# A change to a kernel

A Trainium2 kernel in Tile. Each change is traced through the code before it is run; then its result is given, and at the end why.

## The inputs

From the reference program:

~~~python
D_MODEL = 1024
BATCH = 1
SEQ = 512
DEPTH = 2
D_PLE = 256
HEAD_DIM = 64
N_HEADS_SGU = 4
N_HEADS_RET = 6
N_HEADS_FOX = 6
W_SGU = N_HEADS_SGU * HEAD_DIM
W_RET = N_HEADS_RET * HEAD_DIM
W_FOX = N_HEADS_FOX * HEAD_DIM
D_MIX = W_SGU + W_RET + W_FOX
CHUNK = 128
D_FF = 4 * D_MODEL
CONV_WIDTH = 3
ROPE_BASE = 10000.0
RMS_EPS = 1e-6
IN_SPLIT_SIZES = (W_SGU, W_SGU, W_RET, W_RET, W_RET, W_RET, W_FOX, W_FOX, W_FOX, N_HEADS_FOX)
N_IN = sum(IN_SPLIT_SIZES)
IN_SPLIT_POINTS = tuple(int(v) for v in np.cumsum(IN_SPLIT_SIZES)[:-1])
kernel_name = "hymba_style_sgu_retention_fox_block"
_drawn_inputs = setup_inputs
def setup_inputs(seed: int = 0) -> dict:
    key = jax.random.key(seed)
    ks = jax.random.split(key, 24)
    f32 = jnp.float32
    def nrm(k, shape, scale):
        return jax.random.normal(k, shape, f32) * scale
    def gain(k, shape):
        return 1.0 + 0.05 * jax.random.normal(k, shape, f32)
    return {
        "x": nrm(ks[0], (BATCH, SEQ, D_MODEL), 1.0),
        "p": nrm(ks[1], (DEPTH, BATCH, SEQ, D_PLE), 1.0),
        "positions": jnp.broadcast_to(jnp.arange(SEQ, dtype=jnp.int32)[None, :], (BATCH, SEQ)),
        "mix_pre_g": gain(ks[2], (DEPTH, D_MODEL)),
        "w_in": nrm(ks[3], (DEPTH, D_MODEL, N_IN), D_MODEL ** -0.5),
        "sgu_v_g": gain(ks[4], (DEPTH, N_HEADS_SGU, HEAD_DIM)),
        "sgu_w": nrm(ks[5], (DEPTH, N_HEADS_SGU, CHUNK, CHUNK), CHUNK ** -0.5),
        "sgu_b": 1.0 + 0.01 * jax.random.normal(ks[6], (DEPTH, N_HEADS_SGU, CHUNK), f32),
        "fox_b_f": 3.0 + 0.5 * jax.random.normal(ks[7], (DEPTH, N_HEADS_FOX), f32),
        "w_o": nrm(ks[8], (DEPTH, D_MIX, D_MODEL), D_MIX ** -0.5),
        "mix_post_g": gain(ks[9], (DEPTH, D_MODEL)),
        "ffn_pre_g": gain(ks[10], (DEPTH, D_MODEL)),
        "w_gate": nrm(ks[11], (DEPTH, D_MODEL, D_FF), D_MODEL ** -0.5),
        "w_up": nrm(ks[12], (DEPTH, D_MODEL, D_FF), D_MODEL ** -0.5),
        "conv_w": nrm(ks[13], (DEPTH, CONV_WIDTH, D_FF), CONV_WIDTH ** -0.5),
        "conv_b": nrm(ks[14], (DEPTH, D_FF), 0.01),
        "w_down": nrm(ks[15], (DEPTH, D_FF, D_MODEL), D_FF ** -0.5),
        "ffn_post_g": gain(ks[16], (DEPTH, D_MODEL)),
        "ple_pre_g": gain(ks[17], (DEPTH, D_MODEL)),
        "w_ple_gate": nrm(ks[18], (DEPTH, D_MODEL, D_MODEL), D_MODEL ** -0.5),
        "w_ple_proj": nrm(ks[19], (DEPTH, D_PLE, D_MODEL), D_PLE ** -0.5),
        "ple_post_g": gain(ks[20], (DEPTH, D_MODEL)),
    }
def setup_inputs(seed=0):
    import zlib
    import numpy as np
    out = dict(_drawn_inputs(seed))
    spreads = {}
    factors = {'sgu_v_g': 94.059, 'sgu_b': 200.0, 'conv_b': 8.0, 'ple_pre_g': 4.199, 'fox_b_f': 26.28}
    for name, (base, spread) in spreads.items():
        noise = np.random.default_rng([zlib.crc32(name.encode()), seed]).standard_normal(out[name].shape)
        drawn = base * np.exp(spread * noise) if base else spread * noise
        out[name] = __import__('jax').numpy.asarray(drawn.astype(out[name].dtype))
    for name, factor in factors.items():
        out[name] = (out[name] * factor).astype(out[name].dtype)
    return out
~~~

## The kernel

This version passes the check below. Lines that stand in the diff are not repeated here, as marked.

~~~python
# ... lines 1 to 5 stand in the diff
F32 = mybir.dt.float32
F32R = mybir.dt.float32r
BF16 = mybir.dt.bfloat16
I32 = mybir.dt.int32
AF = mybir.ActivationFunctionType
ALU = mybir.AluOpType
AX = mybir.AxisListType
P = 128
D = 1024
S = 512
NCH = 4
DEPTH = 2
KB = 8
DFF = 4096
NIN = 3206
EPS = 1e-6
# ... lines 22 to 27 stand in the diff
    left = Decimal("6.28318530717958647692528676655900576839433879875021")
    parts = []
    for k in range(4):
        m, e = math.frexp(float(left))
        q = math.floor(m * 64) / 64 if k < 3 else m
        c = float(np.float32(math.ldexp(q, e)))
        parts.append(c)
        left -= Decimal(c)
    parts.append(float(np.float32(float(left))))
    return parts
def constants():
    idx = np.arange(P, dtype=np.float64)
    lg = np.log(1.0 - 2.0 ** (-5.0 - np.arange(6, dtype=np.float64)))
    diff = idx[None, :] - idx[:, None]
    decay = np.where(diff >= 0, np.exp(lg[:, None, None] * np.maximum(diff, 0.0)), 0.0) / 8.0
    qdec = np.exp(lg[:, None] * (idx + 1.0))
    kdec = np.exp(lg[:, None] * (P - 1.0 - idx)) / 8.0
    cd = np.exp(lg * P)
    hf = np.repeat(np.arange(2), 64)
    c = {}
    c["ident"] = np.eye(P)
    c["decay"] = decay.transpose(1, 0, 2).reshape(P, 6 * P)
    c["qdec"] = np.stack([qdec[2 * p + hf] for p in range(3)], 1).reshape(P, 3 * P)
    c["kdec"] = kdec.T
    c["cd"] = np.stack([cd[2 * p + hf] for p in range(3)], 1)
    c["invf"] = (10000.0 ** (-np.arange(32, dtype=np.float64) / 32))[np.arange(P) % 32][:, None]
    c["cum"] = np.concatenate([(idx[:, None] <= idx[None, :]).astype(np.float64), np.ones((P, 384))], 1)
    c["mask"] = np.where(idx[None, :] <= idx[:, None], 0.0, -1e30)
# ... lines 56 to 82 stand in the diff
    ident = const("ident")
    invf = const("invf")
    posi = wk("posi", dt=I32)
    G.dma_start(out=posi, in_=a["positions"][0:1, :].to_broadcast([P, S]))
    mask = wk("mask", (P, P))
    G.dma_start(out=mask, in_=a["c_mask"])
    decay = const("decay")
    qdec = const("qdec")
# ... lines 91 to 102 stand in the diff
        V.tensor_copy(ang, posi)
        V.tensor_scalar(out=ang, in0=ang, scalar1=invf[:, 0:1], scalar2=None, op0=ALU.mult)
        V.tensor_scalar(out=n, in0=ang, scalar1=float(1.0 / (2.0 * np.pi)), scalar2=ROUND, op0=ALU.mult, op1=ALU.add)
        V.tensor_scalar(out=n, in0=n, scalar1=-ROUND, scalar2=None, op0=ALU.add)
        for part in two_pi_parts():
            V.scalar_tensor_tensor(out=ang, in0=n, scalar=-part, in1=ang, op0=ALU.mult, op1=ALU.add)
        V.tensor_scalar(out=ang, in0=ang, scalar1=3.1415925, scalar2=-3.1415925, op0=ALU.min, op1=ALU.max)
        A.activation(sinT, ang, AF.Sin)
        V.scalar_tensor_tensor(out=n, in0=ang, scalar=-1.0, in1=ang, op0=ALU.mult, op1=ALU.max)
        V.tensor_scalar(out=n, in0=n, scalar1=-1.0, scalar2=float(np.pi / 2), op0=ALU.mult, op1=ALU.add)
        A.activation(cosT, n, AF.Sin)
    def rstd(parts, n, width=1, eng=None):
        e = eng or V
        vh = small("vh", width)
        if len(parts) == 2:
            e.tensor_tensor(out=vh, in0=parts[0], in1=parts[1], op=ALU.add)
            src = vh
        else:
            src = parts[0]
        e.tensor_scalar(out=vh, in0=src, scalar1=0.5 / n, scalar2=0.5 * EPS, op0=ALU.mult, op1=ALU.add)
        y = small("y", width)
        yi = y.bitcast(I32)
        e.tensor_scalar(out=yi, in0=vh.bitcast(I32), scalar1=1, scalar2=None, op0=ALU.logical_shift_right)
        e.tensor_scalar(out=yi, in0=yi, scalar1=-1, scalar2=MAGIC, op0=ALU.mult, op1=ALU.add)
        t = small("t", width)
        for _ in range(3):
            if width == 1:
                e.tensor_scalar(out=t, in0=y, scalar1=y[:, 0:1], scalar2=vh[:, 0:1], op0=ALU.mult, op1=ALU.mult)
                e.tensor_scalar(out=y, in0=t, scalar1=1.5, scalar2=y[:, 0:1], op0=ALU.subtract, op1=ALU.mult)
            else:
                e.tensor_tensor(out=t, in0=y, in1=y, op=ALU.mult)
                e.tensor_tensor(out=t, in0=t, in1=vh, op=ALU.mult)
# ... lines 135 to 146 stand in the diff
        r = rstd([ss], D)
        for hf in range(2):
            cs = slice(hf * 512, hf * 512 + 512)
            h = wk("h")
            V.scalar_tensor_tensor(out=h, in0=x[:, c, cs], scalar=r[:, 0:1], in1=g[:, cs], op0=ALU.mult, op1=ALU.mult)
            ps = bank("hps")
            for k in range(4):
                T.transpose(ps[:, k * P:(k + 1) * P], h[:, k * P:(k + 1) * P], ident)
            pv = ps.rearrange("p (k t) -> p k t", k=4)
            ks, ts = slice(hf * 4, hf * 4 + 4), slice(c * P, c * P + P)
            split(hT[:, 0, ks, ts], hT[:, 1, ks, ts], pv)
    def post_chunk(c, halves, g):
        ss, fg = [], []
        for hf, src in enumerate(halves):
            s1 = small("s1", 1)
            A.activation(junk()[:, 0:512], src, AF.Square, accum_out=s1)
            f = wk("fg")
            V.tensor_tensor(out=f, in0=src, in1=g[:, hf * 512:hf * 512 + 512], op=ALU.mult)
            ss.append(s1)
            fg.append(f)
        r = rstd(ss, D)
        for hf in range(2):
# ... lines 169 to 180 stand in the diff
            split(t[:, 0, :], t[:, 1, :], raw[:, hf * 512:hf * 512 + 512])
            ts.append(t)
        return lambda k, i: ts[k // 4][:, i, (k % 4) * P:(k % 4) * P + P]
    def tm_units(w, row, col, n, nk):
        units = []
        for k in range(0, nk, 2):
# ... lines 187 to 193 stand in the diff
                units.append(t)
        return units
    def mm3(ps, l_hi, l_lo, r_hi, r_lo, first, last):
        T.matmul(ps, lhsT=l_hi, rhs=r_hi, start=first, stop=False)
        T.matmul(ps, lhsT=l_hi, rhs=r_lo, start=False, stop=False)
        T.matmul(ps, lhsT=l_lo, rhs=r_hi, start=False, stop=last)
    def tm_mm(ps, act, k, c, u, n, first, last):
        ts = slice(c * P, c * P + P)
        mm3(ps[:, 0:n], act[:, 0, k, ts], act[:, 1, k, ts], u[:, 0, 0:n], u[:, 1, 0:n], first, last)
    def fm_mm(ps, act, w, t0, t1):
        for k in range(KB):
            mm3(ps[:, t0:t1], w(k, 0), w(k, 1), act[:, 0, k, t0:t1], act[:, 1, k, t0:t1], k == 0, k == KB - 1)
    def tm_chunk_major(act, units, n, done):
        nk = len(units)
        for c in range(NCH):
            ps = bank()
            for k in range(nk):
                tm_mm(ps, act, k, c, units[k], n, k == 0, k == nk - 1)
            done(c, ps)
    def to_concat(cc, blk, o):
        ps = bank("cps")
        for c in range(NCH):
            T.transpose(ps[:, c * P:(c + 1) * P], o[:, c * P:(c + 1) * P], ident)
# ... lines 217 to 238 stand in the diff
        ps = bank("sbps")
# ... lines 240 to 246 stand in the diff
        def uv_done(c, ps):
            A.activation(au[:, c, :], ps[:, 0:256], AF.Gelu_apprx_tanh)
            A.activation(av[:, c, :], ps[:, 256:512], AF.Gelu_apprx_tanh)
        tm_chunk_major(hT, tm_units(w_in, 0, C_U, 512, KB), 512, uv_done)
        tm_chunk_major(hT, tm_units(w_in, 0, C_RV, 384, KB), 384, lambda c, ps: V.tensor_copy(rv[:, c, :], ps[:, 0:384]))
        ss = small("ss16", 16, bufs=2)
        for hf in range(2):
            sq = wk("sq")
            src = a16[:, 1536 + hf * 512:1536 + hf * 512 + 512]
            A.activation(sq, src, AF.Square)
            V.tensor_reduce(out=ss[:, hf * 8:hf * 8 + 8], in_=sq.rearrange("p (g d) -> p g d", d=64), axis=AX.X, op=ALU.add)
        r16 = rstd([ss], 64, 16)
        for c in range(NCH):
            v3 = av[:, c, :].rearrange("p (h d) -> p h d", h=4)
            V.tensor_tensor(out=v3, in0=v3, in1=r16[:, c * 4:c * 4 + 4].unsqueeze(2).to_broadcast([P, 4, 64]), op=ALU.mult)
            V.tensor_tensor(out=av[:, c, :], in0=av[:, c, :], in1=gv, op=ALU.mult)
        oa = [wk("oa") for _ in range(2)]
        for c2 in range(2):
            ps = bank("sps")
            pv = ps.rearrange("p (c h d) -> p c h d", c=2, h=4)
            for c in range(2):
                for h in range(4):
                    T.matmul(pv[:, c, h, :], lhsT=wT[:, h * P:(h + 1) * P], rhs=av[:, c2 * 2 + c, h * 64:h * 64 + 64], start=True, stop=True)
            for h in range(4):
                ov = oa[h // 2].rearrange("p (c s d) -> p c s d", c=NCH, s=2)
                V.scalar_tensor_tensor(
                    out=ov[:, c2 * 2:c2 * 2 + 2, h % 2, :], in0=pv[:, :, h, :], scalar=bT[:, h:h + 1],
                    in1=au[:, c2 * 2:c2 * 2 + 2, h * 64:h * 64 + 64], op0=ALU.add, op1=ALU.mult)
        for b in range(2):
            to_concat(cc, b, oa[b])
        tm_chunk_major(hT, tm_units(w_in, 0, C_RG, 384, KB), 384, lambda c, ps: A.activation(sg[:, c, :], ps[:, 0:384], AF.Silu))
        lf = small("lf", 24)
        lfv = lf.rearrange("p (c h) -> p c h", c=NCH)
        def fv_done(c, ps):
            A.copy(fv[:, c, :], ps[:, 0:384])
            V.tensor_tensor(out=lfv[:, c, :], in0=ps[:, 384:390], in1=fb, op=ALU.add)
        tm_chunk_major(hT, tm_units(w_in, 0, C_FV, 390, KB), 390, fv_done)
        e, z, z2, q = (small(n, 24) for n in ("e", "z", "z2", "q"))
        V.scalar_tensor_tensor(out=e, in0=lf, scalar=-1.0, in1=lf, op0=ALU.mult, op1=ALU.max)
        A.activation(e, e, AF.Exp, scale=-1.0)
        V.tensor_scalar(out=z, in0=e, scalar1=2.0, scalar2=None, op0=ALU.add)
        V.reciprocal(z, z)
        V.tensor_tensor(out=z, in0=z, in1=e, op=ALU.mult)
        V.tensor_tensor(out=z2, in0=z, in1=z, op=ALU.mult)
        V.tensor_scalar(out=q, in0=z2, scalar1=1.0 / 17, scalar2=None, op0=ALU.mult)
        for d in (15, 13, 11, 9, 7, 5, 3):
            V.scalar_tensor_tensor(out=q, in0=q, scalar=1.0 / d, in1=z2, op0=ALU.add, op1=ALU.mult)
        V.scalar_tensor_tensor(out=q, in0=q, scalar=1.0, in1=z, op0=ALU.add, op1=ALU.mult)
        V.tensor_scalar(out=lf, in0=lf, scalar1=0.0, scalar2=None, op0=ALU.min)
        V.scalar_tensor_tensor(out=lf, in0=q, scalar=-2.0, in1=lf, op0=ALU.mult, op1=ALU.add)
        if dbg:
            dbg(f"lf{l}", lf)
        ps = bank("cumps")
        for c in range(NCH):
            T.matmul(ps[0:6, c * P:512], lhsT=lfv[:, c, :], rhs=cum[:, 0:512 - c * P], start=c == 0, stop=c == NCH - 1)
        A.copy(cst[:, 0, :], ps[0:6, :])
        V.memset(cst[:, 1, :], 1.0)
        A.mul(cst[:, 2, :], ps[0:6, :], -1.0)
        def fox_proj(p):
            tiles = []
            for i, c0 in enumerate((C_FQ, C_FK)):
                w = fm_unit(w_in, c0 + p * P)
                ps = bank("fps")
                fm_mm(ps, hT, w, 0, S)
                for s in range(2):
                    t = wk("fq" if i == 0 else "fk")
                    if i == 0:
                        A.mul(t[0:64, :], ps[s * 64:s * 64 + 64, :], 0.125)
                    else:
                        A.copy(t[0:64, :], ps[s * 64:s * 64 + 64, :])
                    h = 2 * p + s
                    G.dma_start(out=t[64:66, :], in_=cst[h:h + 1, i:i + 2, :])
                    tiles.append(t)
            return tiles
        def fox_attend(p, tiles):
            o = wk("fo")
            ov = o.rearrange("p (c s d) -> p c s d", c=NCH, s=2)
            for s in range(2):
                h = 2 * p + s
                q, k = tiles[s], tiles[2 + s]
                nm, den = small("nm", 4), small("den", 4)
                ops = bank("ops")
                for c in range(NCH):
                    n = (c + 1) * P
                    ps = bank("sps")
                    T.matmul(ps[:, 0:n], lhsT=q[0:66, c * P:n], rhs=k[0:66, 0:n], start=True, stop=False)
                    T.matmul(ps[:, c * P:n], lhsT=ident_b, rhs=mask_b, start=False, stop=True)
                    V.tensor_reduce(out=nm[:, c:c + 1], in_=ps[:, 0:n], axis=AX.X, op=ALU.max, negate=True)
                    e = wk("pe")
                    A.activation(e[:, 0:n], ps[:, 0:n], AF.Exp, bias=nm[:, c:c + 1], accum_out=den[:, c:c + 1])
                    tp = bank("tps")
                    for j in range(c + 1):
                        T.transpose(tp[:, j * P:(j + 1) * P], e[:, j * P:(j + 1) * P], ident)
                    et = wk("pt")
                    (A.copy if c % 2 else V.tensor_copy)(et[:, 0:n], tp[:, 0:n])
                    for j in range(c + 1):
                        T.matmul(ops[:, c * 64:c * 64 + 64], lhsT=et[:, j * P:(j + 1) * P], rhs=fv[:, j, h * 64:h * 64 + 64], start=j == 0, stop=j == c)
                V.reciprocal(den, den)
                V.tensor_tensor(out=ov[:, :, s, :], in0=ops[:, 0:256].rearrange("p (c d) -> p c d", c=NCH), in1=den.unsqueeze(2).to_broadcast([P, NCH, 64]), op=ALU.mult)
            to_concat(cc, 5 + p, o)
        def ret_proj(p):
            res = []
            for c0 in (C_RQ, C_RK):
                w = fm_unit(w_in, c0 + p * P)
                ps = bank("rps")
                fm_mm(ps, hT, w, 0, S)
                r, m = wk("rr"), wk("rm")
                for s in (0, 64):
                    A.mul(r[s:s + 32, :], ps[s + 32:s + 64, :], -1.0)
                    A.copy(r[s + 32:s + 64, :], ps[s:s + 32, :])
                V.tensor_tensor(out=m, in0=ps, in1=cosT, op=ALU.mult)
                V.tensor_tensor(out=r, in0=r, in1=sinT, op=ALU.mult)
                V.tensor_tensor(out=m, in0=m, in1=r, op=ALU.add)
                res.append(m)
            return res
        def ret_core(p, q, k):
            inn = []
            for s in range(2):
                fs = slice(s * 64, s * 64 + 64)
                ps = bank("ips")
                for c in range(NCH):
                    T.matmul(ps[:, c * P:(c + 1) * P], lhsT=k[fs, c * P:(c + 1) * P], rhs=q[fs, c * P:(c + 1) * P], start=True, stop=True)
                t = wk("inn")
                h = 2 * p + s
                V.tensor_tensor(out=t.rearrange("p (c t) -> p c t", c=NCH), in0=ps.rearrange("p (c t) -> p c t", c=NCH),
                                in1=decay[:, h * P:(h + 1) * P].unsqueeze(1).to_broadcast([P, NCH, P]), op=ALU.mult)
                inn.append(t)
            ps = bank("kps")
            for c in range(NCH - 1):
                T.transpose(ps[:, c * P:(c + 1) * P], k[:, c * P:(c + 1) * P], ident)
            kt = wk("kt")
            for s in range(2):
                h = 2 * p + s
                kv = kt[:, 0:384].rearrange("p (c s d) -> p c s d", c=3, s=2)[:, :, s, :]
                V.tensor_scalar(out=kv, in0=ps[:, 0:384].rearrange("p (c s d) -> p c s d", c=3, s=2)[:, :, s, :], scalar1=kdec[:, h:h + 1], scalar2=None, op0=ALU.mult)
            qd = wk("qd")
            V.tensor_tensor(out=qd.rearrange("p (c t) -> p c t", c=NCH), in0=q.rearrange("p (c t) -> p c t", c=NCH),
                            in1=qdec[:, p * P:(p + 1) * P].unsqueeze(1).to_broadcast([P, NCH, P]), op=ALU.mult)
            kvp = bank("kvps")
            for c in range(NCH - 1):
                for s in range(2):
                    h = 2 * p + s
                    T.matmul(kvp[s * 64:s * 64 + 64, c * 64:c * 64 + 64], lhsT=kt[:, c * P + s * 64:c * P + s * 64 + 64], rhs=rv[:, c, h * 64:h * 64 + 64], start=True, stop=True)
            R = wk("R")
            V.tensor_copy(R[:, 0:64], kvp[:, 0:64])
            for c in (1, 2):
                V.scalar_tensor_tensor(out=R[:, c * 64:c * 64 + 64], in0=R[:, c * 64 - 64:c * 64], scalar=cd[:, p:p + 1], in1=kvp[:, c * 64:c * 64 + 64], op0=ALU.mult, op1=ALU.add)
            ops = [bank("rops") for _ in range(2)]
            for c in range(NCH):
                for s in range(2):
                    h = 2 * p + s
                    fs = slice(s * 64, s * 64 + 64)
                    dst = ops[s][:, c * 64:c * 64 + 64]
                    T.matmul(dst, lhsT=inn[s][:, c * P:(c + 1) * P], rhs=rv[:, c, h * 64:h * 64 + 64], start=True, stop=c == 0)
                    if c:
                        T.matmul(dst, lhsT=qd[fs, c * P:(c + 1) * P], rhs=R[fs, c * 64 - 64:c * 64], start=False, stop=True)
            sq = wk("rsq")
            for s in range(2):
                A.activation(sq[:, s * 256:s * 256 + 256], ops[s][:, 0:256], AF.Square)
            ss = small("ss8", 8, bufs=2)
            V.tensor_reduce(out=ss, in_=sq.rearrange("p (g d) -> p g d", d=64), axis=AX.X, op=ALU.add)
            r8 = rstd([ss], 64, 8)
            o = wk("ro")
            ov = o.rearrange("p (c s d) -> p c s d", c=NCH, s=2)
            sv = sg[:, :, p * P:(p + 1) * P].rearrange("p c (s d) -> p c s d", s=2)
            for s in range(2):
                V.tensor_tensor(out=ov[:, :, s, :], in0=ops[s][:, 0:256].rearrange("p (c d) -> p c d", c=NCH), in1=r8[:, s * 4:s * 4 + 4].unsqueeze(2).to_broadcast([P, NCH, 64]), op=ALU.mult)
            V.tensor_tensor(out=ov, in0=ov, in1=sv, op=ALU.mult)
            to_concat(cc, 2 + p, o)
        f0 = fox_proj(0)
        r0 = ret_proj(0)
        fox_attend(0, f0)
        f1 = fox_proj(1)
        ret_core(0, *r0)
        fox_attend(1, f1)
        r1 = ret_proj(1)
        f2 = fox_proj(2)
        ret_core(1, *r1)
        fox_attend(2, f2)
        r2 = ret_proj(2)
        ret_core(2, *r2)
        if dbg:
            dbg(f"cc{l}", cc.bitcast(F32))
        return cc
    def out_proj(l, cc, g, nxt):
        w = a["w_o"][l]
        order = (0, 1, 5, 6, 7, 2, 3, 4)
# ... lines 434 to 440 stand in the diff
                tm_mm(first[c], cc, k, c, u, 512, i == 0, i == KB - 1)
        def done(c, ps):
            post_chunk(c, (first[c], ps), g)
            nxt(c)
        tm_chunk_major(cc, tm_units(w, 0, 512, 512, KB), 512, done)
    def ffn(l, hT, g, nxt):
        cpar = wk("cpar")
        G.dma_start(out=cpar[0:96, 0:P], in_=a["conv_w"][l].rearrange("j (b f) -> (j b) f", f=P))
# ... lines 449 to 459 stand in the diff
                A.activation(cv, gps, AF.Identity, bias=cw[:, 3, B:B + 1], scale=cw[:, 2, B:B + 1])
                V.scalar_tensor_tensor(out=cv[:, 1:S], in0=gps[:, 0:S - 1], scalar=cw[:, 1, B:B + 1], in1=cv[:, 1:S], op0=ALU.mult, op1=ALU.add)
                V.scalar_tensor_tensor(out=cv[:, 2:S], in0=gps[:, 0:S - 2], scalar=cw[:, 0, B:B + 1], in1=cv[:, 2:S], op0=ALU.mult, op1=ALU.add)
                A.activation(cv, cv, AF.Gelu_apprx_tanh)
                V.tensor_tensor(out=cv, in0=cv, in1=ups, op=ALU.mult)
                split(act[:, 0, b, :], act[:, 1, b, :], cv)
            b = 0
            if q == 0:
                ws = []
                for b in range(2):
                    ws.append(fm_unit(a["w_gate"][l], b * P))
                    ws.append(fm_unit(a["w_up"][l], b * P))
                pss = [bank("gu") for _ in range(4)]
                for t0 in (0, 256):
                    for w, ps in zip(ws, pss):
                        fm_mm(ps, hT, w, t0, t0 + 256)
                finish(0, pss[0], pss[1])
                finish(1, pss[2], pss[3])
                b = 2
            while b < KB:
                col = (q * KB + b) * P
                w = fm_unit(a["w_gate"][l], col)
                gps = bank("gps")
                fm_mm(gps, hT, w, 0, S)
                w = fm_unit(a["w_up"][l], col)
                ups = bank("ups")
                fm_mm(ups, hT, w, 0, S)
                finish(b, gps, ups)
                b += 1
            wd = a["w_down"][l]
            for hf in range(2):
                cs = slice(hf * 512, hf * 512 + 512)
                if q == 3 and hf == 1:
                    def done(c, ps):
                        V.tensor_tensor(out=facc[:, c, 512:1024], in0=ps, in1=facc[:, c, 512:1024], op=ALU.add)
                        post_chunk(c, (facc[:, c, 0:512], facc[:, c, 512:1024]), g)
                        nxt(c)
                    tm_chunk_major(act, tm_units(wd, q * 1024, 512, 512, KB), 512, done)
                    continue
                units = tm_units(wd, q * 1024, hf * 512, 512, KB)
                banks = [bank("dn") for _ in range(NCH)]
                for k in range(KB):
                    for c in range(NCH):
                        tm_mm(banks[c], act, k, c, units[k], 512, k == 0, k == KB - 1)
                for c in range(NCH):
                    if q == 0:
                        A.copy(facc[:, c, cs], banks[c])
                    else:
                        V.tensor_tensor(out=facc[:, c, cs], in0=banks[c], in1=facc[:, c, cs], op=ALU.add)
    def ple_embed(l):
        pT = [wk("pT", (P, 512), F32R) for _ in range(4)]
        for c2 in range(2):
            pr = wk("pr")
            prv = pr.rearrange("p (c n) -> p c n", c=2)
            G.dma_start(out=prv, in_=a["p"][l, 0, c2 * 256:c2 * 256 + 256, :].rearrange("(c p) n -> p c n", p=P))
            for k in range(2):
                ps = bank("pps")
                for c in range(2):
# ... lines 518 to 524 stand in the diff
                ps = bank("eps")
                ts = slice(c * P, c * P + P)
                for k in range(2):
                    mm3(ps, pT[2 * k][:, ts], pT[2 * k + 1][:, ts], units[k][:, 0, :], units[k][:, 1, :], k == 0, k == 1)
                A.copy(e[:, c, hf * 512:hf * 512 + 512], ps)
        return e
    def ple(l, hT, e, g, nxt):
        w = a["w_ple_gate"][l]
        sums = {}
        for hf in range(2):
            cs = slice(hf * 512, hf * 512 + 512)
            def done(c, ps):
                sgm = wk("sgm")
                A.activation(sgm, ps, AF.Sigmoid)
                V.tensor_tensor(out=e[:, c, cs], in0=e[:, c, cs], in1=sgm, op=ALU.mult)
                if hf:
                    post_chunk(c, (e[:, c, 0:512], e[:, c, 512:1024]), g)
                    nxt(c)
            tm_chunk_major(hT, tm_units(w, 0, hf * 512, 512, KB), 512, done)
    ov = out[0].rearrange("(c p) d -> p c d", p=P)
    hT = new_hT()
    for c in range(NCH):
        norm_chunk(c, g_first, hT)
    rotary_tables()
    for l in range(DEPTH):
        cc = mixers(l, hT)
        g_post, g_pre = gain("mix_post_g", l), gain("ffn_pre_g", l)
        hT = new_hT()
        out_proj(l, cc, g_post, lambda c: norm_chunk(c, g_pre, hT))
        if dbg:
            dbg(f"x1_{l}", x)
        g_post, g_pre2 = gain("ffn_post_g", l), gain("ple_pre_g", l)
        hT2 = None
        holder = {}
        def after_ffn(c):
            if "h" not in holder:
                holder["h"] = new_hT()
            norm_chunk(c, g_pre2, holder["h"])
        ffn(l, hT, g_post, after_ffn)
        if dbg:
            dbg(f"x2_{l}", x)
        e = ple_embed(l)
        g_post = gain("ple_post_g", l)
        if l + 1 < DEPTH:
            g_pre3 = gain("mix_pre_g", l + 1)
            nh = {}
            def after_ple(c):
                if "h" not in nh:
                    nh["h"] = new_hT()
                norm_chunk(c, g_pre3, nh["h"])
# ... lines 575 to 588 stand in the diff
    for n, v in given.items():
# ... lines 590 to 596 stand in the diff
    return r.results[0]["out_0_dram"]
~~~

## The check

Each version is built for the chip and then run in the instruction-level simulator with its race detector on. The run must end, and the outputs must be finite and agree with the reference within bounds. A version can fail by a data race, a semaphore race, a deadlock, NaN or inf, wrong values, a read of memory that it has not written, or a refusal by the build. The simulator fills memory that was never written with NaN and refuses most reads of bytes that still belong to an earlier tile. Tile gives a tile its slot at its first write; tiles of one tag take their slots in the order in which the code first writes them, while other ready work may be reordered; a deadlock over slots is found when the kernel is built. The race detector takes semaphore waits and drains, with what follows from them, as order. Queue order serves between TensorE's matmuls and transposes, except in the row-tile case below; on another engine it does not order a compute instruction's write after an earlier compute instruction's read, whatever the distance. It also counts as data races, when nothing orders them, two engines on one PSUM bank and 32-partition quadrant, reads included; two matmuls from different row tiles of one tiling mode into one bank and quadrant; and two Pool instructions in which different Q7 cores both read or both write the same 16 partitions, the cores being counted from each operand's start partition. A wait on an engine's compute instruction covers its earlier compute instructions. Most reads of SBUF or PSUM bytes last written under another tensor's name are refused, padding included.

## Change 1, to the kernel above

~~~diff
--- before.py
+++ after.py
@@ -1,5 +1,6 @@
 from contextlib import ExitStack
 import numpy as np
+import concourse.bacc as bacc
 import concourse.bass as bass
 import concourse.tile as tile
 from concourse import mybir
@@ -22,6 +23,222 @@
 C_U, C_V, C_RQ, C_RK, C_RV, C_RG, C_FQ, C_FK, C_FV, C_FF = 0, 256, 512, 896, 1280, 1664, 2048, 2432, 2816, 3200
 MAGIC = 0x5F3759DF - (1 << 22) - (1 << 31)
 ROUND = 12582912.0
+class Plan:
+    HOP = 90
+    RATE = {"PE": 2.4, "ACT": 1.4, "DVE": 0.96, "POOL": 0.5}
+    FIXED = {"PE": 4, "ACT": 160, "DVE": 68, "POOL": 100, "SP": 60}
+    def __init__(self):
+        self.ops = []
+        self.tiles = {}
+        self.real = {}
+        self.scratch = bacc.Bacc("TRN2", target_bir_lowering=False, num_devices=1)
+    def pool(self, pool, psum=False):
+        def tile_(shape, dt, tag, name, bufs):
+            key = f"t{len(self.tiles)}"
+            self.tiles[key] = [tag, bufs, [], psum, lambda: pool.tile(shape, dt, tag=tag, name=name, bufs=bufs), dt]
+            return self.scratch.dram_tensor(key, shape, dt, kind="Internal").ap()
+        return tile_
+    def map(self, v):
+        if not isinstance(v, bass.AP) or v.tensor.name not in self.tiles:
+            return v
+        key = v.tensor.name
+        if key not in self.real:
+            self.real[key] = self.tiles[key][4]()
+        t = self.real[key]
+        if v.dtype != self.tiles[key][5]:
+            t = t.bitcast(v.dtype)
+        return bass.AP(t.tensor, v.offset, v.ap)
+    def engine(self, name, eng):
+        plan = self
+        class Engine:
+            def __getattr__(self, method):
+                def record(*args, **kw):
+                    plan.record(name, getattr(eng, method), method, args, kw)
+                return record
+        return Engine()
+    @staticmethod
+    def region(ap):
+        dims = [tuple(d) for d in ap.ap]
+        step, parts = dims[0]
+        p0, f0 = divmod(ap.offset, step) if step else (0, ap.offset)
+        runs = [(f0, f0 + 1)]
+        for st, n in reversed(dims[1:]):
+            if st == 0 or n == 1:
+                continue
+            lo, hi = runs[0]
+            if len(runs) == 1 and st <= hi - lo:
+                runs = [(lo, hi + st * (n - 1))]
+            else:
+                runs = [(a + i * st, b + i * st) for i in range(n) for a, b in runs]
+        return p0, p0 + parts, runs
+    @staticmethod
+    def overlap(a, b):
+        if a[0] >= b[1] or b[0] >= a[1]:
+            return False
+        return any(x0 < y1 and y0 < x1 for x0, x1 in a[2] for y0, y1 in b[2])
+    def record(self, engine, fn, method, args, kw):
+        i = len(self.ops)
+        outs, ins = [], []
+        first = True
+        for k, v in [(None, v) for v in args] + list(kw.items()):
+            if not isinstance(v, bass.AP):
+                continue
+            is_out = k in ("out", "accum_out") or (k is None and first)
+            if k is None:
+                first = False
+            (outs if is_out else ins).append(v)
+        deps, news, used = set(), [], []
+        for aps, write in ((ins, False), (outs, True)):
+            for ap in aps:
+                name = ap.tensor.name
+                if name not in self.tiles:
+                    continue
+                t = self.tiles[name]
+                used.append(name)
+                if not t[2]:
+                    news.append(name)
+                r = self.region(ap)
+                for j, w, q in t[2]:
+                    if (write or w) and j != i and j not in deps and self.overlap(r, q):
+                        deps.add(j)
+                t[2].append((i, write, r))
+        self.ops.append((engine, fn, args, kw, deps, news, used, self.cost(engine, method, outs, ins, kw), i))
+    def cost(self, engine, method, outs, ins, kw):
+        if "dma" in method:
+            n = 4.0
+            for d in outs[0].shape:
+                n *= d
+            return self.FIXED["SP"], n
+        n = 1
+        for d in outs[0].shape[1:]:
+            n *= d
+        if method in ("tensor_reduce",):
+            n = 1
+            for d in ins[0].shape[1:]:
+                n *= d
+        c = self.FIXED[engine]
+        if engine == "PE":
+            if method == "transpose":
+                return 108, 0
+            dt = kw["lhsT"].dtype
+            if dt == F32R:
+                return max(n, 256) / 2.4 + 2, 0
+            return n * (4 if dt == F32 else 1) / 2.4 + 4, 0
+        rate = self.RATE[engine]
+        if method == "reciprocal":
+            rate /= 8
+        if engine == "DVE" and method in ("tensor_copy",) and not self.tiles[ins[0].tensor.name][3]:
+            rate *= 2
+        return c + n / rate, 0
+    def issue(self):
+        import heapq
+        ops = self.ops
+        n = len(ops)
+        left = [0] * n
+        users = [[] for _ in range(n)]
+        for i, o in enumerate(ops):
+            left[i] = len(o[4])
+            for j in o[4]:
+                users[j].append(i)
+        uses = {}
+        for o in ops:
+            for t in set(o[6]):
+                uses[t] = uses.get(t, 0) + 1
+        fifo, slots = {}, {}
+        for o in ops:
+            for t in o[5]:
+                tag, bufs = self.tiles[t][0], self.tiles[t][1]
+                fifo.setdefault(tag, []).append(t)
+                slots.setdefault(tag, [0] * bufs)
+        head = {tag: 0 for tag in fifo}
+        ready_at = [0.0] * n
+        names = ("PE", "ACT", "DVE", "POOL", "SP")
+        free = {e: 0.0 for e in names}
+        waiting = {e: [] for e in names}
+        ready = {e: [] for e in names}
+        done_at = [0.0] * n
+        dma_free = 0.0
+        order = []
+        parked = {}
+        finish = []
+        def offer(i, now):
+            o = ops[i]
+            at = ready_at[i]
+            for t in o[5]:
+                tag = self.tiles[t][0]
+                if fifo[tag][head[tag]] != t:
+                    parked.setdefault(tag, []).append(i)
+                    return
+                if not slots[tag]:
+                    parked.setdefault(tag, []).append(i)
+                    return
+            for t in o[5]:
+                tag = self.tiles[t][0]
+                at = max(at, heapq.heappop(slots[tag]))
+                head[tag] += 1
+            heapq.heappush(waiting[o[0]], (max(at, now), o[8], i))
+            for t in o[5]:
+                unpark(self.tiles[t][0], now)
+        def unpark(tag, now):
+            for k in sorted(parked.pop(tag, [])):
+                offer(k, now)
+        def complete(i, now):
+            for t in set(ops[i][6]):
+                uses[t] -= 1
+                if not uses[t]:
+                    tag = self.tiles[t][0]
+                    heapq.heappush(slots[tag], now)
+                    unpark(tag, now)
+            for j in users[i]:
+                if ops[i][0] != "PE" or ops[j][0] != "PE":
+                    release(j, now)
+        def release(j, now):
+            left[j] -= 1
+            ready_at[j] = max(ready_at[j], now)
+            if not left[j]:
+                offer(j, now)
+        for i in range(n):
+            if not left[i]:
+                offer(i, 0.0)
+        now = 0.0
+        while len(order) < n:
+            progress = False
+            for e in names:
+                while waiting[e] and waiting[e][0][0] <= now:
+                    _, pr, i = heapq.heappop(waiting[e])
+                    heapq.heappush(ready[e], (pr, i))
+                if ready[e] and free[e] <= now:
+                    _, i = heapq.heappop(ready[e])
+                    busy, nbytes = ops[i][7]
+                    free[e] = now + busy
+                    end = now + busy + self.HOP
+                    if nbytes:
+                        dma_free = max(dma_free, now + 700) + nbytes / 330.0
+                        end = dma_free + 1400
+                    order.append(i)
+                    heapq.heappush(finish, (end, i))
+                    if e == "PE":
+                        for j in users[i]:
+                            if ops[j][0] == "PE":
+                                release(j, now + busy)
+                    progress = True
+            if progress:
+                continue
+            nxt = [finish[0][0]] if finish else []
+            for e in names:
+                if ready[e]:
+                    nxt.append(free[e])
+                elif waiting[e]:
+                    nxt.append(max(free[e], waiting[e][0][0]))
+            t = min(x for x in nxt)
+            now = max(now, t)
+            while finish and finish[0][0] <= now:
+                _, i = heapq.heappop(finish)
+                complete(i, now)
+        self.span = now
+        for i in order:
+            o = ops[i]
+            o[1](*[self.map(v) for v in o[2]], **{k: self.map(v) for k, v in o[3].items()})
 def two_pi_parts():
     import math
     from decimal import Decimal
@@ -56,27 +273,30 @@
     return {k: np.ascontiguousarray(v.astype(np.float32)) for k, v in c.items()}
 def body(ctx, tc, a, out, dbg=None):
     nc = tc.nc
-    V, A, G, T = nc.vector, nc.scalar, nc.gpsimd, nc.tensor
+    plan = Plan()
+    V, A, G, T, SY = (plan.engine(n, e) for n, e in (
+        ("DVE", nc.vector), ("ACT", nc.scalar), ("POOL", nc.gpsimd), ("PE", nc.tensor), ("SP", nc.sync)))
     cp = ctx.enter_context(tc.tile_pool(name="cp", bufs=1))
     wp = ctx.enter_context(tc.tile_pool(name="wp", bufs=1))
     pp = ctx.enter_context(tc.tile_pool(name="pp", bufs=8, space=bass.MemoryType.PSUM))
+    cpt, wpt, ppt = plan.pool(cp), plan.pool(wp), plan.pool(pp, True)
     def bank(name="ps"):
-        return pp.tile([P, 512], F32, tag="ps", name=name)
+        return ppt([P, 512], F32, tag="ps", name=name, bufs=8)
     def wk(name, shape=(P, 512), dt=F32):
-        return wp.tile(list(shape), dt, tag="wk", name=name, bufs=11)
+        return wpt(list(shape), dt, tag="wk", name=name, bufs=11)
     def small(name, n, dt=F32, bufs=4):
-        return wp.tile([P, n], dt, tag=f"{name}_{n}", name=name, bufs=bufs)
+        return wpt([P, n], dt, tag=f"{name}_{n}", name=name, bufs=bufs)
     def const(name, q=G):
         ap = a["c_" + name]
-        t = cp.tile(list(ap.shape), F32, name="k_" + name)
+        t = cpt(list(ap.shape), F32, tag="k_" + name, name="k_" + name, bufs=1)
         q.dma_start(out=t, in_=ap)
         return t
-    x = cp.tile([P, NCH, D], F32, name="x")
+    x = cpt([P, NCH, D], F32, tag="x", name="x", bufs=1)
     xv = a["x"][0].rearrange("(c p) d -> p c d", p=P)
     for c in range(NCH):
-        nc.sync.dma_start(out=x[:, c, :], in_=xv[:, c, :])
+        SY.dma_start(out=x[:, c, :], in_=xv[:, c, :])
     def gain(name, l):
-        t = wp.tile([P, D], F32, tag="gbc", name=f"{name}{l}", bufs=2)
+        t = wpt([P, D], F32, tag="gbc", name=f"{name}{l}", bufs=2)
         G.dma_start(out=t, in_=a[name][l:l + 1, :].to_broadcast([P, D]))
         return t
     g_first = gain("mix_pre_g", 0)
@@ -91,12 +311,12 @@
     kdec = const("kdec")
     cd = const("cd")
     cum = const("cum")
-    ident_b = cp.tile([P, P], BF16, name="ident_b")
-    mask_b = cp.tile([P, P], BF16, name="mask_b")
+    ident_b = cpt([P, P], BF16, tag="ident_b", name="ident_b", bufs=1)
+    mask_b = cpt([P, P], BF16, tag="mask_b", name="mask_b", bufs=1)
     V.tensor_copy(ident_b, ident)
     V.tensor_copy(mask_b, mask)
-    sinT = cp.tile([P, S], F32, name="sinT")
-    cosT = cp.tile([P, S], F32, name="cosT")
+    sinT = cpt([P, S], F32, tag="sinT", name="sinT", bufs=1)
+    cosT = cpt([P, S], F32, tag="cosT", name="cosT", bufs=1)
     def rotary_tables():
         ang = wk("ang")
         n = wk("angn")
@@ -135,12 +355,12 @@
                 e.scalar_tensor_tensor(out=y, in0=t, scalar=1.5, in1=y, op0=ALU.subtract, op1=ALU.mult)
         return y
     def junk():
-        return wp.tile([P, D], BF16, tag="junk", name="junk", bufs=1)
+        return wpt([P, D], BF16, tag="junk", name="junk", bufs=1)
     def split(dst_hi, dst_lo, src):
         A.copy(dst_hi, src)
         V.tensor_tensor(out=dst_lo, in0=src, in1=dst_hi.bitcast(F32), op=ALU.subtract)
     def new_hT():
-        return wp.tile([P, 2, KB, S], F32R, tag="hT", name="hT")
+        return wpt([P, 2, KB, S], F32R, tag="hT", name="hT", bufs=1)
     def norm_chunk(c, g, hT):
         ss = small("ss", 1)
         A.activation(junk(), x[:, c, :], AF.Square, accum_out=ss)
@@ -169,12 +389,12 @@
             cs = slice(hf * 512, hf * 512 + 512)
             V.scalar_tensor_tensor(out=x[:, c, cs], in0=fg[hf], scalar=r[:, 0:1], in1=x[:, c, cs], op0=ALU.mult, op1=ALU.add)
     def raw_tile():
-        return wp.tile([P, 1024], F32, tag="raw", name="raw", bufs=3)
+        return wpt([P, 1024], F32, tag="raw", name="raw", bufs=3)
     def whl_tile():
-        return wp.tile([P, 2, 512], F32R, tag="whl", name="whl", bufs=8)
+        return wpt([P, 2, 512], F32R, tag="whl", name="whl", bufs=8)
     def fm_unit(w, col):
         raw = raw_tile()
-        nc.sync.dma_start(out=raw.rearrange("p (k n) -> p k n", k=KB), in_=w[:, col:col + P].rearrange("(k p) n -> p k n", p=P))
+        SY.dma_start(out=raw.rearrange("p (k n) -> p k n", k=KB), in_=w[:, col:col + P].rearrange("(k p) n -> p k n", p=P))
         ts = []
         for hf in range(2):
             t = whl_tile()
@@ -187,7 +407,7 @@
             raw = raw_tile()
             rv = raw.rearrange("p (k n) -> p k n", k=2)
             r0 = row + k * P
-            nc.sync.dma_start(out=rv[:, :, 0:n], in_=w[r0:r0 + 2 * P, col:col + n].rearrange("(k p) n -> p k n", p=P))
+            SY.dma_start(out=rv[:, :, 0:n], in_=w[r0:r0 + 2 * P, col:col + n].rearrange("(k p) n -> p k n", p=P))
             for j in range(2):
                 t = whl_tile()
                 split(t[:, 0, 0:n], t[:, 1, 0:n], rv[:, j, 0:n])
@@ -217,22 +437,22 @@
         split(cc[:, 0, blk, :], cc[:, 1, blk, :], ps)
     def mixers(l, hT):
         w_in = a["w_in"][l]
-        big = wp.tile([P, 4096], F32, tag="big", name="mixb")
-        a16 = wp.tile([P, 4096], F32, tag="a16", name="mixa")
+        big = wpt([P, 4096], F32, tag="big", name="mixb", bufs=1)
+        a16 = wpt([P, 4096], F32, tag="a16", name="mixa", bufs=1)
         rv = big[:, 0:1536].rearrange("p (c n) -> p c n", c=NCH)
         sg = big[:, 1536:3072].rearrange("p (c n) -> p c n", c=NCH)
         au = big[:, 3072:4096].rearrange("p (c n) -> p c n", c=NCH)
         fv = a16[:, 0:1536].rearrange("p (c n) -> p c n", c=NCH)
         av = a16[:, 1536:2560].rearrange("p (c n) -> p c n", c=NCH)
         cst = a16[0:6, 2560:4096].rearrange("p (r t) -> p r t", r=3)
-        cc = wp.tile([P, 2, KB, S], F32R, tag="act", name="cc")
+        cc = wpt([P, 2, KB, S], F32R, tag="act", name="cc", bufs=1)
         wn = wk("sguw")
         G.dma_start(out=wn.rearrange("p (h s) -> p h s", h=4), in_=a["sgu_w"][l].rearrange("h t s -> t h s"))
         G.affine_select(out=wn, in_=wn, pattern=[[0, 4], [-1, P]], compare_op=ALU.is_ge, fill=0.0, base=0, channel_multiplier=1)
         ps = bank("wtps")
         for h in range(4):
             T.transpose(ps[:, h * P:(h + 1) * P], wn[:, h * P:(h + 1) * P], ident)
-        wT = wp.tile([P, 512], F32, tag="wT", name="wT")
+        wT = wpt([P, 512], F32, tag="wT", name="wT", bufs=1)
         A.copy(wT, ps)
         sb = wk("sgub", (P, P))
         G.dma_start(out=sb[0:4, :], in_=a["sgu_b"][l])
@@ -240,7 +460,7 @@
         T.transpose(ps[:, 0:4], sb[0:4, :], ident[0:4, 0:4])
         bT = small("bT", 4, bufs=2)
         V.tensor_copy(bT, ps[:, 0:4])
-        gv = wp.tile([P, 256], F32, tag="gv", name="gv")
+        gv = wpt([P, 256], F32, tag="gv", name="gv", bufs=1)
         G.dma_start(out=gv, in_=a["sgu_v_g"][l].rearrange("h d -> (h d)").unsqueeze(0).to_broadcast([P, 256]))
         fb = small("fb", 6, bufs=2)
         G.dma_start(out=fb, in_=a["fox_b_f"][l:l + 1, :].to_broadcast([P, 6]))
@@ -434,7 +654,7 @@
         first = [bank("wo0") for _ in range(NCH)]
         for i, k in enumerate(order):
             raw = raw_tile()
-            nc.sync.dma_start(out=raw[:, 0:512], in_=w[k * P:(k + 1) * P, 0:512])
+            SY.dma_start(out=raw[:, 0:512], in_=w[k * P:(k + 1) * P, 0:512])
             u = whl_tile()
             split(u[:, 0, :], u[:, 1, :], raw[:, 0:512])
             for c in range(NCH):
@@ -449,11 +669,11 @@
         G.dma_start(out=cpar[96:128, 0:P], in_=a["conv_b"][l].rearrange("(b f) -> b f", f=P))
         ps = bank("cpps")
         T.transpose(ps[:, 0:P], cpar[:, 0:P], ident)
-        cw = wp.tile([P, 4, 32], F32, tag="cw", name="cw")
+        cw = wpt([P, 4, 32], F32, tag="cw", name="cw", bufs=1)
         V.tensor_copy(cw, ps[:, 0:P].rearrange("p (j b) -> p j b", j=4))
-        facc = wp.tile([P, NCH, D], F32, tag="big", name="facc")
+        facc = wpt([P, NCH, D], F32, tag="big", name="facc", bufs=1)
         for q in range(4):
-            act = wp.tile([P, 2, KB, S], F32R, tag="act", name="act")
+            act = wpt([P, 2, KB, S], F32R, tag="act", name="act", bufs=1)
             def finish(b, gps, ups):
                 B = q * KB + b
                 cv = wk("cv")
@@ -518,7 +738,7 @@
                     T.transpose(ps[:, c * P:(c + 1) * P], prv[:, c, k * P:(k + 1) * P], ident)
                 ts = slice(c2 * 256, c2 * 256 + 256)
                 split(pT[2 * k][:, ts], pT[2 * k + 1][:, ts], ps[:, 0:256])
-        e = wp.tile([P, NCH, D], F32, tag="a16", name="e")
+        e = wpt([P, NCH, D], F32, tag="a16", name="e", bufs=1)
         for hf in range(2):
             units = tm_units(a["w_ple_proj"][l], 0, hf * 512, 512, 2)
             for c in range(NCH):
@@ -575,14 +795,14 @@
             ple(l, holder["h"], e, g_post, after_ple)
             hT = nh["h"]
         else:
-            ple(l, holder["h"], e, g_post, lambda c: nc.sync.dma_start(out=ov[:, c, :], in_=x[:, c, :]))
+            ple(l, holder["h"], e, g_post, lambda c: SY.dma_start(out=ov[:, c, :], in_=x[:, c, :]))
+    plan.issue()
 _INS = ["x", "p", "positions", "mix_pre_g", "w_in", "sgu_v_g", "sgu_w", "sgu_b", "fox_b_f", "w_o", "mix_post_g",
         "ffn_pre_g", "w_gate", "w_up", "conv_w", "conv_b", "w_down", "ffn_post_g", "ple_pre_g", "w_ple_gate",
         "w_ple_proj", "ple_post_g"]
 def kernel(**inputs):
-    import concourse.bacc as _bacc
     from concourse.bass_utils import run_bass_kernel_spmd as _run
-    nc = _bacc.Bacc("TRN2", target_bir_lowering=False, num_devices=1)
+    nc = bacc.Bacc("TRN2", target_bir_lowering=False, num_devices=1)
     arrays, aps = {}, {}
     given = {n: np.ascontiguousarray(inputs[n]) for n in _INS}
     given.update({"c_" + n: v for n, v in constants().items()})
@@ -590,7 +810,7 @@
         arrays[f"in_{n}_dram"] = v
         aps[n] = nc.dram_tensor(f"in_{n}_dram", v.shape, mybir.dt.from_np(v.dtype), kind="ExternalInput").ap()
     out = nc.dram_tensor("out_0_dram", (1, S, D), F32, kind="ExternalOutput").ap()
-    with tile.TileContext(nc) as tc:
+    with tile.TileContext(nc, linearize=False) as tc:
         with ExitStack() as ctx:
             body(ctx, tc, aps, out)
     r = _run(nc, [arrays], core_ids=[0])
~~~

### Trace

1. Hunks in order.
   - An import of `bacc` is added.
   - Class `Plan` records every engine call against scratch DRAM APs, computes dependencies, simulates five engines and replays the calls in a new order.
   - `body` wraps the engines. Tags `wk` (11 slots), `ps` (8 banks), the smalls, and `x`, `ident_b`, `sinT` and similar are allocated through plan pools.
   - `hT`, `big`, `a16`, `act`, `wT`, `gv` and `cw` get explicit bufs; `junk`, `raw` (3) and `whl` (8) keep theirs.
   - `nc.sync` becomes `SY`, and `plan.issue()` closes `body`.
   - `kernel` uses the module import and passes `linearize=False`.

2. Space. Every shape, tag and bufs count equals the old one. The pool default was 1 where `bufs=1` is now written. The cp tiles each get their own tag, the variable or constant name. Nothing grows.

3. Are outputs told from inputs? `is_out = k in ("out", "accum_out") or (k is None and first)`. `T.transpose(ps.., h.., ident)` gives one output and two inputs. `T.matmul(ps, lhsT=, rhs=)` gives ps as output. `A.activation(junk(), x.., AF.Square, accum_out=ss)` gives two outputs. Scalars `r[:, 0:1]`, `bias=` and `scale=` APs fall to the inputs. `V.memset(cst[:, 1, :], 1.0)` gives an output. No printed call puts an output under another keyword.

4. Do regions understate an access? For `cst = a16[0:6, 2560:4096]`, step is 4096 and offset 2560, so p0=0 and f0=2560. `cst[h:h+1, i:i+2, :]` at h=3, i=1 has offset 3*4096+3072, giving p0=3, f0=3072 and columns 3072 to 4096. The strided `ov[:, :, s, :]` has inner run 64, then step 128 > 64, and expands into four exact runs. The merge test `st <= hi - lo` joins only touching runs. Zero steps are skipped. The sets are exact or wider.

5. Does `map` address the same bytes? Offset and pattern come from a contiguous tensor of the same shape. The bitcasts used (F32R to F32, F32 to I32) keep 4-byte elements, so element offsets hold. A tile is created at its first mapped call, which is its first writer, since readers depend on it.

6. Can reordering break slots? `if fifo[tag][head[tag]] != t: parked` makes first writes follow code order per tag. A slot returns only in `complete`, after all `uses`. For `wk`, tile 12 is written only when one of the first 11 has had its last use simulated, hence issued earlier. The replay order therefore never asks for a slot whose release lies later in the order. `norm_chunk` has one call opening both junk and `ss`: both heads are tested before either pop, so no half allocation. Could the planner itself run dry at `min(x for x in nxt)`? It applies the same per-tag FIFO and counts as the passing version.

7. Are cross-engine races possible? The semaphores still come from Tile on the replayed order, so a missing plan edge can change values but not leave an access unordered. PSUM bank overlap between engines is likewise serialized by Tile.

8. A gap in the plan: `deps` compare element regions, but `start=True` clears the written bits of the whole 2 KiB bank on the touched quadrants (the Trainium skill's PSUM page). Groups in disjoint columns of one bank have no edge. Candidates are fox `ops`, retention `rops`, and the `gu` halves. SGU, `kvps` and `ips` use `start=True, stop=True` once per region and accumulate nothing. `sps` and `cumps` matmuls overlap one another, so they keep order.

9. Fox `ops`, column groups c*64. Could c=3's four matmuls (111 ns each) be cut by c=2's start? The wk FIFO is e0, pt0, e1, pt1 and so on, so Exp c=3 is offered only once copy c=2 is offered at T. Chunk 3 then needs Exp 526+90, four transposes 432+90 and a copy 526+90, about 1750 ns. Copy c=2 on DVE needs 468+90 plus at most one running op, about 600. It arrives first. Inside a group, `release(j, now + busy)` equals `free["PE"]`, and the heap takes the lowest index, so j=1 precedes any later start. For c=0 against c=1 the figures are about 291+600 against 1172, again in order without a lower-index backlog.

10. Retention `rops`, the serious place. Group c is an `inn` matmul with `start=True`, then `qd` x R with `start=False`. If R is late, c=2's start clears c=1's bits and the later add overwrites. From kt s=0 starting on DVE at 0: complete 358; kt s=1 complete 626; qd runs 536 to 1137; the R0 copy 1137 to 1272, complete 1362. PE: three kvp s=0 from 358 to 691, three s=1 to 1024, c0s0 to 1135, c0s1 to 1246, c1s0 start to 1357. R0 is missing by 5 ns, so c1s1's start (the other bank) runs to 1468, then c1s0's add wins by index. c=2 starts only at 1690. R1 is ready at 1587 and R2 at 1812, before c3's add near 2245. The order holds if DVE is otherwise idle.

11. Would a filler DVE op (601 ns split) take the gap at 1272? R1 would then land near 2098, and c3s0 would start at 1912 and damage c2. Fillers must escape the FIFOs. The following attend needs `wk` after `ro` and banks after `cps`, so it is blocked. Only raw/whl splits remain, at most 8 slots, freed while the previous projection runs on PE. The last of them are likely split during the eight `ips` matmuls and the two `inn` products, and before `ret_core(2)` during the m/r/m chain too, ahead of the gap. Quiet is likely in all six calls but is not proven.

12. `gu` halves: the 256-column group needs hT chunks 2 and 3, written later than chunks 0 and 1. The lowest-index rule finishes t0=0 first, provided both weight tiles are present. These are prefetched while `post_chunk` and `norm_chunk` run.

13. `linearize=False`: its effect is not shown. The Trainium skill does not say.

14. Weighing. No build, space or race fault was found. The one real exposure is the missing whole-bank edge for accumulation groups, met first in `rops`. The hand-run schedule keeps groups intact through index priority, `heapq.heappush(ready[e], (pr, i))`, and the FIFO in `offer`. A pass is expected, with wrong values as the main alternative.

Verdict before the run: it passes the check (chance of passing: 64 in 100).

### Result

The version deadlocked.

~~~text
DeadlockException: Deadlock detected!
Tile mixa_99 (needed by I-100, InstMemset from kernel.py::241) is waiting for a slot of tag 'a16' of pool 'wp' (bufs=1); all of that tag's slots are held by mixa_64.
Tile ffn_post_g0_2543 (needed by I-2544, InstDMACopy from kernel.py::241) is waiting for a slot of tag 'gbc' of pool 'wp' (bufs=2); all of that tag's slots are held by ffn_pre_g0_268, mix_post_g0_103.
Tile fk_999 (needed by I-1000, InstDMACopy from kernel.py::241) is waiting for a slot of tag 'wk' of pool 'wp' (bufs=11); all of that tag's slots are held by cpar_105, cpar_109, fk_992, fk_994, fk_997, fq_978, fq_980, fq_982, fq_985, fq_987, fq_989.
Tile whl_1306 (needed by I-1307, InstTensorCopy from kernel.py::241) is waiting for a slot of tag 'whl' (without tag= or offset=, a tile's tag is its name) of pool 'wp' (bufs=8); all of that tag's slots are held by whl_1011, whl_1034, whl_1046, whl_1069, whl_1081, whl_1114, whl_1119, whl_1153.
Tile raw_1338 (needed by I-1339, InstDMACopy from kernel.py::241) is waiting for a slot of tag 'raw' (without tag= or offset=, a tile's tag is its name) of pool 'wp' (bufs=3); all of that tag's slots are held by raw_1078, raw_1127, raw_1171.
If the tiles on a line above must be live at the same time, raise bufs= for their tag or give some of them another tag.
  line 813, in kernel: with tile.TileContext(nc, linearize=False) as tc:
~~~

## Trying a fix

The message says `mixa_99`, needed by an `InstMemset`, waits on tag `a16` (bufs=1), held by `mixa_64`. `news` holds only the first recorded access, and only `news` passes the FIFO and slot test in `offer`. `V.memset(cst[:, 1, :], 1.0)` overlaps nothing earlier in its tile, so it gets no edge, is offered at time 0 in both layers, and `map` creates both tiles. The `conv_b` DMA does the same for `cpar_105` and `cpar_109`; the `G.dma_start(out=t[64:66, :]...` writes need only `cst`, so six fq and three fk tiles fill `wk`'s 11 and `fk_999` waits. Change 1's `if not t[2]:` set it off; step 5 missed disjoint writers. Every later access can be given an edge to its tile's opener; `record` supplies it for all these places at once.

~~~diff
--- before.py
+++ after.py
@@ -98,4 +98,6 @@
                 if not t[2]:
                     news.append(name)
+                elif t[2][0][0] != i:
+                    deps.add(t[2][0][0])
                 r = self.region(ap)
                 for j, w, q in t[2]:
~~~

Every use now follows its tile's opener, so holders in the replay order never exceed `bufs`. The added edges point to lower indices and close no cycle; counts and space stay. The schedule shifts, and accumulation groups in one bank still lack a whole-bank edge: in `gu`, a `t0=256` start between two halves of a `t0=0` group would break that group, as could late `R` in `rops`. That hidden fault is the main risk. Chance of passing: 62 in 100.

The patched version stopped with an error in the simulator.

~~~text
RuntimeError: I-1370: start=True matmul into rops_1363 clears the has_written bits of its PSUM bank on partitions 0-127 while an accumulation group is still open there (no stop=True yet): that group's next start=False matmul would overwrite its partial sums instead of accumulating
~~~

### A second try, on top of the first

The slot deadlock is gone, since the build now completes; the fault it hid shows. `I-1370`, a `start=True` matmul into `rops_1363`, falls in an open group. In `ret_core` each c above 0 opens with `inn` times `rv`, `stop=c == 0`, and closes with `qd` times `R`, which also waits for DVE's `R`. Change 1's `self.overlap(r, q)` compares columns alone, so the next c's start at `dst`, 64 columns on, has no edge to that closing matmul and overtakes it when `R` is late. The start clears the bits of the whole bank. Step 8 named the gap; step 10's timing did not protect it. A repair can keep TensorE writes to one bank tile in code order, which closes every group first; in `record` it also covers fox `ops` and `gu`.

~~~diff
--- before.py
+++ after.py
@@ -102,5 +102,5 @@
                 r = self.region(ap)
                 for j, w, q in t[2]:
-                    if (write or w) and j != i and j not in deps and self.overlap(r, q):
+                    if (write or w) and j != i and j not in deps and (self.overlap(r, q) or (engine == "PE" and write and w and self.ops[j][0] == "PE")):
                         deps.add(j)
                 t[2].append((i, write, r))
~~~

TensorE writes only PSUM, and each PSUM tile is one bank, so the new edges replay every bank's matmuls in code order, where each group ends before the next start. They point to lower indices, so no cycle arises, and TensorE-to-TensorE release follows issue. Counts and space stay. Different banks may still interleave, which is harmless. What remains is a further fault that the stopped run has not reached, such as an unforeseen reordering of values; that weighs less. Chance of passing: 80 in 100.

The patched version passed the check.

The runs confirm both causes: the slot deadlock went with the opener edges, the open group with the bank edges. One sentence of the second try needs correcting: `overlap` compares partitions as well as columns, and what it leaves out is the bank. The patched version was not run on a chip. It cures both faults but adds more order than needed: the memset now waits for the first `av` write, and the `start=True, stop=True` matmuls of `ips` and `kvps` keep code order though none accumulates. The `gu` and fox `ops` hazards were not tested alone.

## Why change 1 failed

Tile gives a slot at a tile's first write in the order of the calls it receives, a rule of the check. Before the change those were the code's own order, in which each tile's opener came first.

The second rule is the hardware's: a `start=True` matmul clears written bits over its whole bank on the quadrants it touches, as the Trainium skill's PSUM page has it. Code order and TensorE's queue order had kept each group whole.

On a chip. The build stops while the instructions are being ordered, so no program exists and nothing reaches a chip.

The trace in hindsight. Step 6 went wrong. It read `fifo[tag][head[tag]] != t: parked` as covering every first write, and concluded that replay "never asks for a slot whose release lies later". It did not ask which op carries the tile in `o[5]`. Its closing claim, that the planner applies the same per-tag FIFO and counts as the passing version, is false for the same reason. Step 5 called the first mapped call the first writer, which is true, but that need not be the first recorded one.

Step 4 had already examined the `cst` slices and found the regions exact. Exactness is what leaves the memset without an edge: its columns 3072 to 3584 meet no `av` or `fv` write.

Step 8 was right about the missing whole-bank edge, and step 14 named the place where it showed, `rops`, but it was not the one real exposure. Steps 9 and 10 defended the groups by hand timing of a schedule that rested on a gate with a hole, and step 11's "Fillers must escape the FIFOs" is no safeguard, since later writes to disjoint regions escape them. With the slots mended, a start still fell in an open group, so step 14's claim that the schedule "keeps groups intact" through index priority and the FIFO in `offer` was false. The patched version holds the order by edges, which no change in timing can undo.

To carry over. When a change replays calls in a planned order with its own slot accounting, list each tile's writers of disjoint regions and check that whichever is issued first takes the slot, not only the one recorded first. Where a PSUM start could fall in a group still open in its bank and quadrants, give it an edge too, and do not rest that order on estimated times.
